# A change to a kernel

A Trainium2 kernel in raw Bass. Each change is traced through the code before it is run; then its result is given, and at the end why.

## The inputs

From the reference program:

~~~python
D_MODEL = 1024
BATCH = 1
SEQ = 512
DEPTH = 1
MIX_WIDTH = D_MODEL
MLSTM_WIDTH = D_MODEL // 2
MLSTM_HEADS = 4
MLSTM_HEAD_DIM = MLSTM_WIDTH // MLSTM_HEADS
CHUNK = 64
CONV_WIDTH = 4
POOL_WIDTH = MIX_WIDTH - MLSTM_WIDTH
POOL_WINDOWS = (2, 4, 8, 16)
POOL_GROUP = POOL_WIDTH // len(POOL_WINDOWS)
N_IN = 4 * MLSTM_WIDTH + 2 * MLSTM_HEADS + POOL_WIDTH
MEM_LEN = 256
XATTN_HEADS = 4
XATTN_HEAD_DIM = D_MODEL // XATTN_HEADS
N_EXPERTS = 16
N_GROUPS = 4
EXPERTS_PER_GROUP = N_EXPERTS // N_GROUPS
TOP_K = 2
D_EXPERT = D_MODEL // 4
MOE_BLOCK = 128
DEEPNORM_ALPHA = (2 * DEPTH) ** 0.25
DEEPNORM_BETA = (8 * DEPTH) ** -0.25
LN_EPS = 1e-5
GRID_W = 64
CTX_LEN = 256
N_MIXERS = 3
HY_ORDER = 2
HY_FILTER_WIDTH = 64
HY_EMB_DIM = 33
HY_INNER_MLPS = 2
HY_DECAY_TARGET = 1e-2
HY_SHORT_DECAY_PCT = 0.3
HY_LONG_DECAY_PCT = 1.5
RW_HEAD_DIM = 64
RW_HEADS = D_MODEL // RW_HEAD_DIM
RW_DECAY_LORA = max(32, int(round(1.8 * D_MODEL ** 0.5 / 32)) * 32)
RW_GN_EPS = 64e-5
def setup_inputs(seed=0):
    out = dict(first_inputs(seed))
    for name, value in second_inputs(seed + 1).items():
        if name != "x":
            out[name + "_2"] = value
    return out
def setup_inputs(seed=0):
    import zlib
    import numpy as np
    out = dict(_drawn_inputs(seed))
    spreads = {}
    factors = {'b_i': 64.0,
     'head_norm_g': 4.231,
     'router_bias': 2.877,
     'ln_moe_b': 2.857,
     'hy_b_in_2': 3.639,
     'hy_conv_b_2': 3.456,
     'hy_f_b1_2': 2.795,
     'hy_f_freq_2': 8.0,
     'hy_b_out_2': 3.732,
     'pool_scale': 3.311}
    for name, (base, spread) in spreads.items():
        noise = np.random.default_rng([zlib.crc32(name.encode()), seed]).standard_normal(out[name].shape)
        drawn = base * np.exp(spread * noise) if base else spread * noise
        out[name] = __import__('jax').numpy.asarray(drawn.astype(out[name].dtype))
    for name, factor in factors.items():
        out[name] = (out[name] * factor).astype(out[name].dtype)
    return out
~~~

## The kernel

This version passes the check below. Parts that the changes do not touch are left out, as marked.

~~~python
from contextlib import ExitStack
import numpy as np
import concourse.bass as bass
from concourse import mybir
P = 128
D = 1024
KD = D // P
S = 512
ST = S // P
MEM = 256
HEADS = 4
DH = 128
# ... lines 13 to 43 left out
BASE = {}
_n = 0
for _name, _units in STREAM:
    BASE[_name] = _n
    _n += _units
UNITS = _n
HIGH = 4
MOE1_UNITS = 6 * PAIRS - 3
HYOUT_SLOT = [5, 0, 1, 4]
BY_SLOTS = [(0, 1), (4, 3)]
BACK_SLOT = 2
TURN = {name: BASE[name] - BASE["in"] for name, _ in STREAM[1:]}
HYIN_END = TURN["hyin"] + 12
IN_ORDER = (0, 1, 2, 3, 4, 5, 8, 9, 6, 7)
MOD_EARLY = 16
MOD_SUMS = 4
SPECTRUM_AT = [(2 * f + 1, 2 * f + 2) for f in range(6)] + [(13, 13), (14, 15)]
def starting_at(p):
    return [f for f, at in enumerate(SPECTRUM_AT) if at[0] == p]
def ending_at(p):
    return [f for f, at in enumerate(SPECTRUM_AT) if at[1] == p]
HY_FIRST = 3
def split_slot(n):
    if n < TURN["hyin"]:
        return n % RING
    return (n + HY_FIRST) % RING if n < HYIN_END else HYOUT_SLOT[n - HYIN_END]
def uses_through(u):
    return u + 1 + (MOE1_UNITS if u >= TURN["hyin"] else 0)
# ... lines 72 to 77 stand in the diff
FIRST_SPILL = min(p for p in range(PAIRS) if TURN_OF[p] >= NE // 2)
def first_up(p):
    return 0 if p == 0 else 6 * p - 2
VECS = [("conv", 32), ("head_g", 4), ("pool_scale", 4), ("ln_mix_g", 8), ("ln_mix_b", 8), ("ln_x_g", 8),
        ("ln_x_b", 8), ("ln_moe_g", 8), ("ln_moe_b", 8), ("mod_b", 48), ("ln_g2", 16), ("ln_b2", 16),
        ("hy_b_in", 24), ("hy_conv_w", 72), ("hy_conv_b", 24), ("hy_f_bias", 16), ("hy_b_out", 8), ("c", 8)]
VAT = {}
_n = 0
for _name, _units in VECS:
    VAT[_name] = _n
    _n += _units
NVEC = _n
TWO_PI = 6.283185307179586
PI_HI = 6.28125
PI_LO = TWO_PI - PI_HI
ROUND = 12582912.0
PI_IN = 3.1415925
QUARTERS = 4
QC = D // QUARTERS
CHUNKS = 2 * QUARTERS
HALF = S // 2
def folded_tables():
    n = 2 * S
    t, g = np.arange(HALF), np.arange(HALF)
    even = 2.0 * np.pi * (((2 * t[:, None] + 1) * (2 * g[None, :])) % (2 * n)) / (2 * n)
    odd = 2.0 * np.pi * (((2 * t[:, None] + 1) * (2 * g[None, :] + 1)) % (2 * n)) / (2 * n)
    sine = np.sin(even)
    sine[:, 0] = 1.0 - 2.0 * (t % 2)
# ... lines 106 to 148 left out
class Count:
    def __init__(self, sem):
        self.sem, self.n, self.i, self.per, self.first = sem, 0, None, 0, 0
    def at(self, more=0):
        v = self.n + more
        return v if self.i is None else v + self.i * self.per
# ... lines 155 to 162 left out
class Banks:
    def __init__(self, psum, banks, filled, emptied):
        self.psum, self.banks = psum, banks
        self.filled, self.emptied = Count(filled), Count(emptied)
    def bank(self, more=0):
        return self.psum[:, self.banks[(self.filled.n + more) % len(self.banks)], :]
def build(nc, ins, out):
    with ExitStack() as ctx:
        def sb(name, shape):
            return ctx.enter_context(nc.sbuf_tensor(name, shape, F32))
        def sem(name):
            return ctx.enter_context(nc.semaphore(name))
# ... lines 175 to 177 left out
        def part(name, shape):
            return ctx.enter_context(nc.sbuf_tensor(name, shape, F32R))
# ... lines 180 to 183 left out
        arena = under("arena", [P, 6, KD * S])
        arena_low = [part(f"arena_low{r}", [P, KD * S]) for r in range(6)]
        psum = ctx.enter_context(nc.psum_tensor("psum", [P, 8, 512], F32))
# ... lines 187 to 227 left out
        def region(r, at=0, tiles=KD, width=S):
            return arena[:, r, at:at + tiles * width].rearrange("p (k n) -> p k n", k=tiles)
        def low_region(r, at=0, tiles=KD, width=S):
            return arena_low[r][:, at:at + tiles * width].rearrange("p (k n) -> p k n", k=tiles)
        mod_in = [arena[:, 5, UNIT * b:UNIT * b + UNIT].rearrange("p (k n) -> p k n", k=KD) for b in range(2)]
        mod_in.append(ring[:, RING, :].rearrange("p (k n) -> p k n", k=KD))
        mod_in += [arena[:, 2, UNIT * b:UNIT * b + UNIT].rearrange("p (k n) -> p k n", k=KD) for b in range(2)]
        mod_sum = [scratch[:, 0, 0:COLS], scratch[:, 0, COLS:2 * COLS], arena[:, 4, 3840:4096],
# ... lines 236 to 253 left out
        arg = arena[:, 4, 0:512]
        zfeat, fw1 = arena[0:EMB, 4, 1024:1536], arena[0:EMB, 4, 768:896]
        fw2 = arena[0:HW, 4, 512:768].rearrange("p (n m) -> p n m", n=2)
# ... lines 257 to 265 left out
        def values_at(t, h):
# ... lines 267 to 269 left out
            return arena[:, r, at + h % 2:at + h % 2 + DH], arena[:, r, at:at + DH + 1]
        def values_of(h, tiles):
            at = 257 * (h // 2) + 129 * (h % 2)
            return arena[:, 3, 0:514 * tiles].rearrange("p (t n) -> p t n", t=tiles)[:, :, at:at + DH]
        def weighted(h):
            at = 512 * 4 if h % 2 == 0 else 512 * 5 + 336
            return psum.rearrange("p b n -> p (b n)")[:, at:at + 176 * ST].rearrange("p (t n) -> p t n", t=ST)
        u_pad = arena[:, 4, 0:528]
        pool_a = arena[:, 4, 528:1056]
        pool_b = arena[:, 4, 1056:1584]
        rows = [arena[0:HEADS, 4, 1584 + 512 * n:2096 + 512 * n] for n in range(4)]
# ... lines 281 to 296 left out
        x_blk = [arena[:, 4, D * r:D * r + D] for r in range(2)]
# ... lines 298 to 300 left out
        y_blk = [arena[:, 5, 6 * FE + D * r:6 * FE + D * r + D] for r in range(2)]
# ... lines 302 to 319 left out
                halves = [zf_first[:, 0:1024], zf_first[:, 1024:2048]]
            else:
                halves = [arena_low[4][:, 1024 * b:1024 * b + 1024], arena_low[4][:, 2048 + 1024 * b:3072 + 1024 * b]]
            return [a.rearrange("p (a k n) -> p a k n", a=2, k=2) for a in halves]
        by_kc = [ring[:, BY_SLOTS[b][0], :].rearrange("p (j a n) -> p j a n", j=4, a=2) for b in range(2)]
        by_ks = [ring[:, BY_SLOTS[b][1], :].rearrange("p (j a n) -> p j a n", j=4, a=2) for b in range(2)]
        k_in = [ring[:, 6 + b, :].rearrange("p (a j n) -> p a j n", a=2, j=4) for b in range(2)]
        forward_np, inverse_np = folded_tables()
        fold_const = [nc.inline_tensor(a, f"fold_table{n}").ap() for n, a in enumerate(parts_of(forward_np))]
        back_const = nc.inline_tensor(inverse_np, "back_table").ap()
        taps_np, signs_np = filter_tables()
        tap_const = [nc.inline_tensor(a, f"tap_table{n}").ap() for n, a in enumerate(parts_of(taps_np))]
        signs_const = nc.inline_tensor(signs_np, "signs").ap()
        zfeat_const = nc.inline_tensor(filter_features(), "filter_features").ap()
        window_const = nc.inline_tensor(filter_windows(), "filter_windows").ap()
        h_tok = region(5, 0, ST, D)
        x_sel_t = region(2, 1024, KD, P)
        y_sel = region(4, 2048, 1, D)
        onehot = region(4, 3072, ST, P)
        onehot_g = region(4, 3584, ST, P)
        hid2 = region(2, 2048, 1, FF)
        hid2_t = region(4, 0, FF // P, P)
        scat = scratch[:, 0, :]
        def hid2_part(n):
            return hid2[:, 0, 512 * n:512 * n + 512].rearrange("p (a j) -> p a j", a=4)
        def two_units(r):
            return ring[:, r:r + 2, :].rearrange("p a n -> p (a n)")
        moe2_slot = [two_units(BACK_SLOT), arena[:, 3, :]]
# ... lines 348 to 353 stand in the diff
        fixed = [route[:, 5, 8 + NE * n:8 + NE * n + NE] for n in range(3)] + [route[:, 5, 56:57]]
        def of_token(n):
            return route[:, 3, ST * n:ST * n + ST]
        work_t = arena[0:NE, 4, 3072:3584]
        mask_t = arena[0:NE, 4, 3584:4096]
        hy_row = scratch
        abs_sum = scratch[:, 1, 0:QC]
        signs = arena_low[5][:, 3584:3584 + QC].rearrange("p (k n) -> p k n", k=2)
        wgate_in = route[:, 0, :].rearrange("p (k n) -> p k n", k=KD)
        poolw = scratch[:, 1, :].rearrange("p (k n) -> p k n", k=4)
        ptmp = scratch
        ln_stat = scratch[:, :, 0:P]
        top8 = sb("top8", [NE, 8])
        s_arrived = [sem(f"arrived{r}") for r in range(RING)]
        s_arrived2 = [sem(f"expert_arrived{r}") for r in range(RING2)]
        s_late = [sem(f"expert_last_half{e}") for e in range(2)]
        s_used = sem("units_used")
        s_ma, s_ea = sem("act_filled"), sem("act_emptied")
        s_md, s_ed = sem("dve_filled"), sem("dve_emptied")
        s_whi, s_wlo = sem("weights_high"), sem("weights_low")
        s_bhi = sem("bank_high")
        s_fhi, s_flo = sem("features_high"), sem("features_low")
        s_const = sem("pool_consts")
        s_net = sem("network_in")
        s_vec = sem("vectors_in")
        s_wpad = sem("gate_weights_zero")
        s_tapin = sem("filter_tables_in")
        s_win = [sem(f"window_in{b}") for b in range(2)]
# ... lines 382 to 413 left out
        s_rstd = sem("rstd")
# ... lines 415 to 419 left out
        s_lnc = sem("ln_centred")
        s_lnq = sem("ln_square")
        s_lnm = sem("ln_scaled")
# ... lines 423 to 437 left out
        s_xrow = sem("token_rows_stored")
        s_xblk = [sem(f"block_in{r}") for r in range(2)]
        s_arrived1 = [sem(f"moe1_arrived{r}") for r in range(RING1)]
        s_si1 = sem("silu1")
        s_hid = sem("hidden1")
        s_yst = [sem(f"block_out{r}") for r in range(2)]
        s_back = [[sem(f"rows_back{t}_{k}") for k in range(2)] for t in range(ST)]
        s_cmb = sem("experts_summed")
        s_rowv, s_rown = sem("row_inverse_var"), sem("rows_normal")
        s_posb = sem("pos_biased")
        s_pos0 = sem("first_pos_in")
        s_rowe = sem("rows_emptied_by_dve")
        s_pos = sem("pos_in")
        s_px = sem("pos_added")
        s_uc = sem("hy_conv")
        s_tab = sem("fold_tables_in")
        s_kin = [sem(f"spectrum_in{b}") for b in range(2)]
        s_fold = sem("z_folded")
        s_tf, s_te = sem("fold_turned"), sem("fold_emptied")
        s_if, s_ie = sem("inverse_filled"), sem("inverse_emptied")
        s_by = sem("spectrum_products")
        s_fix = sem("spectrum_ends")
        s_k = sem("spectrum_summed")
        s_zb = sem("z_biased")
        s_zu = sem("z_updates")
        s_z1 = sem("z_next")
        s_hyo = [sem(f"hyout_arrived{u}") for u in range(4)]
        s_top = sem("top_ready")
# ... lines 466 to 471 stand in the diff
        def _(sp):
            used = Count(s_used)
            turn = [0]
            arrived = s_arrived
            def load(src, columns=WIDE, held=None):
                slots = len(arrived)
                slot_ = turn[0] % slots
                if used.i is not None or turn[0] >= slots:
                    sp.wait_ge(s_used, used.at(1 - slots))
                dst = moe2_slot[slot_][:, 0:columns] if arrived is s_arrived2 else ring[:, slot_, :]
                if held is None:
                    sp.dma_start(dst, src).then_inc(arrived[slot_], 16)
                else:
                    sp.dma_start(dst, src, cond=held).then_inc(arrived[slot_], 16)
                used.n += 1
                turn[0] += 1
                return slot_
            def modulation_in(u):
                b = modulation_slot(u)
                if u in (MOD_EARLY + 1, MOD_EARLY + 2):
                    sp.wait_ge(s_num, HEADS - 2 + u - MOD_EARLY)
                elif u >= 3:
                    sp.wait_ge(s_mod, u - 1 if u >= MOD_EARLY - 1 and u <= MOD_EARLY else u - 2)
                sp.dma_start(mod_in[b].rearrange("p k n -> p (k n)"), ins["stream"][BASE["mod"] + u])\
                    .then_inc(s_min[b], 16)
            half = UNIT // 2
            sp.dma_start(x[:, 0:2, :], ins["x"][:, 0:2, :]).then_inc(s_x[0], 16)
            sp.dma_start(ring[:, 0, 0:half], ins["stream"][BASE["in"]][:, 0:half]).then_inc(s_first, 16)
# ... lines 500 to 651 left out
        def _(pool):
# ... lines 653 to 665 left out
            pool.memset(arena[:, 3, 0:257 * 7].rearrange("p (i n) -> p i n", i=7)[:, :, DH:DH + 1], 1.0)\
# ... lines 667 to 720 left out
                for f in ending_at(p):
                    if f + 1 < CHUNKS:
                        fold_sum(f + 1)
            pool.wait_ge(s_place, 1)
            for r in range(2):
                pool.wait_ge(s_yst[r], 16 * (PAIRS // 2 + r))
            for t in range(ST):
                for k in range(2):
                    pool.indirect_dma_start(picked[k][:, t, :], None, y_places,
                                            bass.IndirectOffsetOnAxis(ap=place_of[:, k, t:t + 1], axis=0))\
                        .then_inc(s_back[t][k], 16)
            pool.wait_ge(s_pos0, 16)
            pool.wait_ge(s_cmb, ST)
            for t in range(2):
                at = slice(P * t, P * t + P)
                pool.wait_ge(s_ea, ROWS_BACK + 2 * t + 2)
                pool.tensor_tensor(x[:, :, at], x[:, :, at], pos_late[:, :, at], ALU.add).then_inc(s_px, 1)
            for i in range(CHUNKS):
                kc, ks = by_kc[i % 2], by_ks[i % 2]
                pool.wait_ge(s_by, i + 1)
                pool.tensor_copy(kc[0:1, 0, 1, :], ks[0:1, 0, 1, :]).then_inc(s_fix, 1)
                pool.wait_ge(s_fix, 2 * i + 1)
                pool.memset(ks[0:1, 0, :, :], 0.0).then_inc(s_fix, 1)
                pool.wait_ge(s_fix, 2 * i + 2)
                pool.tensor_tensor(kc[:, :, 0, :], kc[:, :, 0, :], ks[:, :, 1, :], ALU.subtract).then_inc(s_k, 1)
                if i < CHUNKS - 1:
                    pool.tensor_tensor(ks[:, :, 0, :], ks[:, :, 0, :], kc[:, :, 1, :], ALU.add).then_inc(s_k, 1)
            pool.wait_ge(s_ea, ROOT_ROWS + 1)
# ... lines 749 to 754 stand in the diff
            bk_d = Banks(psum, [4, 5, 6, 7], s_md, s_ed)
            unit_no = Count(s_used)
            turn = [0]
            owed = []
            arrived = s_arrived
            def begin(b):
                if b.filled.i is not None or b.filled.n >= len(b.banks):
                    pe.wait_ge(b.emptied.sem, b.filled.at(1 - len(b.banks)))
                return b.bank()
            def mm(o, lhs, rhs, start, stop, ends=None, tr=False):
                if tr:
                    ins_ = pe.transpose(o, lhs, rhs)
                else:
                    ins_ = pe.matmul(o, lhs, rhs, start=start, stop=stop)
                if ends is not None:
                    ends.filled.inc(ins_)
                elif owed:
                    ins_.then_inc(owed.pop(0), 1)
                return ins_
            def begin_next(b):
                if b.filled.n + 1 >= len(b.banks):
                    pe.wait_ge(b.emptied.sem, b.filled.at(2 - len(b.banks)))
                return b.bank(1)
            def read(b, ago=0):
                pe.wait_ge(b.emptied.sem, b.filled.at(-ago))
            def unit():
                slots = len(arrived)
                slot_ = turn[0] % slots
                turns = turn[0] // slots + 1
                v = 16 * turns if unit_no.i is None else unit_no.i * (16 * unit_no.per // slots) + 16 * turns
# ... lines 785 to 787 left out
                return moe2_slot[slot_] if arrived is s_arrived2 else ring[:, slot_, :]
# ... lines 789 to 867 left out
            ln_no = [0]
# ... lines 869 to 881 left out
            def along_rows(stat, ready=lambda: None, first=0):
                o = begin(bk_d)
                keep_busy(o, first)
                ready()
                for t in range(ST):
                    pick = ident[:, 32 * t:32 * t + 1].broadcast_to([P, P])
                    mm(o[:, P * t:P * t + P], pick, stat, True, True, bk_d if t == ST - 1 else None)
            def layer_norm(src, sq, ready, means=token_means):
                means(src, ready)
                read(bk_d)
                along_rows(ln_stat[:, 0, :])
                token_means(sq, lambda k: pe.wait_ge(s_lnq, KD * ln_no[0] + k + 1), 4, 1)
                ln_no[0] += 1
                along_rows(ln_stat[:, 1, :], lambda: pe.wait_ge(s_rstd, HEADS + ln_no[0]), 6)
# ... lines 896 to 909 left out
            note["qk"] = bk_d.filled.n
# ... lines 911 to 934 left out
            note["u"] = bk_a.filled.n
# ... lines 936 to 944 left out
            def pool_weights():
                note["pool_out"] = bk_d.filled.n
# ... lines 947 to 960 left out
            score_of = [psum[:, 0, :], psum[:, 1, P:S], psum[:, 3, 2 * P:S], psum[:, 1, 0:P]]
            def largest(h):
# ... lines 963 to 965 left out
                mm(psum[:, 2, :], pick, rows[2], True, True).then_inc(s_largest, 1)
# ... lines 967 to 982 left out
            def turned(h):
# ... lines 984 to 986 left out
                for t in range(ST):
                    ins_ = mm(psum[:, 7, P * t:P * t + P], centred[h % 2][:, t, :], ident[:], True, True, tr=True)
# ... lines 989 to 1002 left out
            bk_m = Banks(psum, [0, 1, 2, 3], s_mix, s_mixe)
# ... lines 1004 to 1029 left out
            def after_values(u):
                if u == 0:
                    pe.wait_ge(s_rstd, HEADS + ln_no[0])
                    along_rows(ln_stat[:, 1, :])
# ... lines 1034 to 1037 left out
            along_rows(ln_stat[:, 0, :])
            project(4, mem_high, mem_low, bk_a, MEM, fresh=2)
            token_means(region(5), lambda k: pe.wait_ge(s_lnq, k + 1))
            ln_no[0] += 1
# ... lines 1042 to 1044 left out
            note["scores"] = bk_d.filled.n
# ... lines 1046 to 1052 left out
            for h in range(HEADS):
# ... lines 1054 to 1064 left out
                note["o_x", h] = bk_a.filled.n
# ... lines 1066 to 1083 left out
            note["router"] = bk_a.filled.n
# ... lines 1085 to 1106 left out
            def block_turned(p):
# ... lines 1108 to 1117 left out
                note["x_blk", p] = bk_d.filled.n
            def up(p, between=lambda: None):
                o = begin(bk_d)
                pe.wait_ge(s_ed, note["x_blk", p])
# ... lines 1122 to 1135 left out
                note["up", p] = bk_d.filled.n
            def hidden_turned(p):
# ... lines 1138 to 1144 left out
                note["hid_t", p] = bk_a.filled.n
            def down(p, between=lambda: None):
                w = [unit() for _ in range(experts_of(p))]
                pe.wait_ge(s_ea, note["hid_t", p])
# ... lines 1149 to 1283 left out
            def squares_of(t):
                pe.wait_ge(s_lnq, KD * ln_no[0] + 2 * t + 2)
# ... lines 1286 to 1295 left out
            ln_no[0] += 1
            pe.wait_ge(s_ed, bk_d.filled.at(-1))
            along_rows(ln_stat[:, 0, :])
            along_rows(ln_stat[:, 1, :], lambda: pe.wait_ge(s_rstd, HEADS + ln_no[0]), 6)
            note["u_hy"] = bk_a.filled.n
            bk_t = Banks(psum, [0, 1], s_tf, s_te)
            bk_i = Banks(psum, [2, 3], s_if, s_ie)
# ... lines 1303 to 1352 left out
            note["hyout"] = bk_a.filled.n
# ... lines 1354 to 1360 left out
            along_rows(ln_stat[:, 0, :])
            keep_busy(begin(bk_a), 4)
            sums = [begin(bk_d), begin_next(bk_d)]
            for k in range(KD + 1):
                if k < KD:
                    pe.wait_ge(s_lnc, KD * ln_no[0] + k + 1)
# ... lines 1367 to 1369 left out
                if k:
                    pe.wait_ge(s_lnq, KD * ln_no[0] + k)
# ... lines 1372 to 1374 left out
            ln_no[0] += 1
# ... lines 1376 to 1383 left out
            pe.wait_ge(s_rstd, HEADS + ln_no[0])
            for t in range(ST):
                pick = ident[:, 32 * t:32 * t + 1].broadcast_to([P, P])
                mm(o[:, P * t:P * t + P], pick, ln_stat[:, 1, :], True, True, bk_a if t == ST - 1 else None)
# ... lines 1388 to 1404 left out
            note["h_rows"] = bk_a.filled.n
# ... lines 1406 to 1420 left out
            pe.wait_ge(s_ea, note["h_rows"])
            assert not owed
            arrived, turn[0] = s_arrived2, 0
            note["moe2_a"], note["moe2_d"] = bk_a.filled.n, bk_d.filled.n
            with pe.Fori(0, NE // 2) as i:
# ... lines 1426 to 1429 left out
                for b in (bk_a, bk_d):
                    if b is bk_d:
                        read(bk_d)
                    o = [b.bank(n) for n in range(4)]
                    for k in range(KD):
                        if b is bk_a and k % 2 == 0:
# ... lines 1436 to 1473 left out
                            for e in range(2):
                                mm(o[n][CAP * e:CAP * e + CAP, :], hid2_t[:, 4 * k + a, CAP * e:CAP * e + CAP],
                                   w[e][:, D * a + 512 * n:D * a + 512 * n + 512], k == 0 and a == 0,
                                   last, bk_a if last and e == 1 else None)
                    used()
                    used()
                read(bk_a)
                for n in range(KD):
                    o = begin(bk_d)
                    if owed:
                        mm(o[:, 0:1], y_sel[:, 0, P * n:P * n + P], scat[:, 0:1], True, True)
                    mm(o, y_sel[:, 0, P * n:P * n + P], scat, True, True, bk_d)
                assert not owed
                leave(entry)
            note["moe2_end"] = bk_d.filled.n
            note["stats"] = bk_a.filled.n
            stats = [begin(bk_a), begin_next(bk_a)]
            for k in range(KD + 1):
                for n, (src, done) in enumerate(((x, k), (region(3), k - 1))):
                    if done in (-1, KD):
                        continue
                    if n == 0:
                        summed(done)
                    else:
                        pe.wait_ge(s_lnq, KD * ln_no[0] + done + 1)
                    for t in range(ST):
                        last = done == KD - 1 and t == ST - 1
                        mm(stats[n][32 * t:32 * t + 32, 0:P], mean_w[:, 0:32], src[:, done, P * t:P * t + P],
# ... lines 1502 to 1508 stand in the diff
            step = Count(s_astep)
            inv_var = [0]
            ln_no = [0]
            def take():
                act.wait_ge(s_ma, bk.filled.at(1))
                o = bk.bank()
                bk.filled.n += 1
                return o
            def empty(o, dst, func=ACT.Identity, **more):
                bk.emptied.inc(act.activation(dst, o, func, **more))
            def let_go(o):
                bk.emptied.inc(act.activation(tiny[0:1, 0, 7:8], o[0:1, 0:1], ACT.Copy))
            high_parts = Count(s_whi)
            def split(units=1):
                for _ in range(units):
                    n = high_parts.n
                    if n < HYIN_END:
                        act.wait_ge(s_arrived[split_slot(n)], 16 * (n // RING + 1))
                    else:
                        act.wait_ge(s_hyo[n - HYIN_END], 16)
                    if n >= HIGH:
                        act.wait_ge(s_used, uses_through(n - HIGH))
                    high_parts.inc(act.activation(w_high[n % HIGH][:], ring[:, split_slot(n), :], ACT.Copy))
            def high(dst, src, func=ACT.Copy, **more):
                act.activation(dst, src, func, **more).then_inc(s_fhi, 1)
            def layer_norm(cen, sq, gain, shift, dst, parted=False, then=lambda k: None):
                for k in range(KD):
                    act.wait_ge(s_lnc, KD * ln_no[0] + k + 1)
# ... lines 1537 to 1539 left out
                rstd(ln_stat[:, 1, :], ln_stat[:, 1, :])
                yield
                scale_out(cen, gain, shift, dst, parted, then)
            def scale_out(cen, gain, shift, dst, parted=False, then=lambda k: None):
                for k in range(KD):
                    act.wait_ge(s_lnm, KD * ln_no[0] + k + 1)
# ... lines 1546 to 1550 left out
                ln_no[0] += 1
            def rstd(dst, src):
                inv_var[0] += 1
                act.wait_ge(s_rv, inv_var[0])
                act.activation(dst, src, ACT.Sqrt).then_inc(s_rstd, 1)
# ... lines 1556 to 1560 left out
            def modulation_products(u):
                b = modulation_slot(u)
                act.wait_ge(s_min[b], 16 * modulation_use(u))
                for k in range(KD):
                    ins_ = act.activation(mod_in[b][:, k], mod_in[b][:, k], ACT.Copy, scale=csil[:, k:k + 1])
# ... lines 1566 to 1568 left out
            act.activation(tiny[0:1, 0, 6:7], zero[0:1, :], ACT.Copy)
# ... lines 1570 to 1574 left out
            act.activation(w_high[0][:, 0:half], ring[:, 0, 0:half], ACT.Copy).then_inc(s_fwhi, 1)
# ... lines 1576 to 1579 left out
            high_parts.inc(act.activation(w_high[0][:, half:UNIT], ring[:, 0, half:UNIT], ACT.Copy))
# ... lines 1581 to 1594 left out
            for n in range(KD):
                act.wait_ge(s_ed, note["qk"] + n + 1)
# ... lines 1597 to 1604 left out
            note["v"] = bk.filled.n
# ... lines 1606 to 1646 left out
            note["acol"] = bk.emptied.at()
# ... lines 1648 to 1654 left out
            def exps(h):
# ... lines 1656 to 1658 left out
                for j in KEYS:
                    act.activation(decays[h % 2][:, j, P * j:S], psum[:, 2, P * j:S], ACT.Exp,
                                   bias=acol[:, 0, j, h:h + 1]).then_inc(s_exp, 1)
            exps(0)
            for h in range(HEADS):
                if h + 1 < HEADS:
                    exps(h + 1)
                if h == 0:
                    for g in range(4):
                        act.wait_ge(s_ed, note["pool_out"] + g + 1)
# ... lines 1669 to 1718 left out
            def exps_x(h):
                p_exp = p_exps[h % 2]
                for t in range(ST):
                    act.wait_ge(s_ed, note["scores"] + ST * h + t + 1)
# ... lines 1723 to 1746 left out
            def silu_of(p):
                held = CAP * experts_of(p)
                at = slice(P - held, P) if p == PAIRS - 1 else slice(0, held)
                act.wait_ge(s_md, note["up", p])
                o = psum[:, 4 + (note["up", p] - 1) % 4, :]
# ... lines 1752 to 1782 left out
            for p in range(1, PAIRS - 1):
# ... lines 1784 to 1786 left out
                for f in starting_at(p):
                    act.wait_ge(s_folds, 2 * f + 2)
                    act.activation(tap_parts[0], tap_fold, ACT.Copy).then_inc(s_tfh, 1)
# ... lines 1790 to 1802 left out
            for n in range(PADS):
                o = take()
                if n == PADS - 1:
                    bk.emptied.inc(act.activation(tiny[0:1, 0, 7:8], o[0:1, 0:1], ACT.Copy), PADS)
# ... lines 1807 to 1811 left out
            def normal_rows(t):
# ... lines 1813 to 1816 left out
                step.inc(act.activation(shift, shift, ACT.Copy, scale=over))
# ... lines 1818 to 1849 left out
            bk.emptied.inc(act.activation(tiny[0:1, 0, 7:8], zero[0:1, :], ACT.Copy), 4)
            rstd(ln_stat[:, 1, :], ln_stat[:, 1, :])
# ... lines 1852 to 1854 left out
            def high_of_fold(i):
                for a in range(2):
                    act.wait_ge(s_tf, 2 * i + a + 1)
                    act.activation(z_parts(i)[0][:, a], psum[:, a, :].rearrange("p (k n) -> p k n", k=2), ACT.Copy)\
# ... lines 1859 to 1868 left out
            for i in range(CHUNKS + 1):
                if i + 1 < CHUNKS:
                    high_of_fold(i + 1)
                if i:
                    order, q = (i - 1) // QUARTERS, (i - 1) % QUARTERS
                    act.wait_ge(s_fold, i)
                    for m in range(2 * q, 2 * q + 2):
                        z = u_hy[0][:, m, :]
                        act.activation(z, z, ACT.Copy, scale=z_gain[:, 8 * order + m:8 * order + m + 1]).then_inc(s_zb, 1)
# ... lines 1878 to 1891 left out
            for k in range(KD):
                act.wait_ge(s_lnc, KD * ln_no[0] + k + 1)
                act.activation(region(5)[:, k, :], region(2)[:, k, :], ACT.Square).then_inc(s_lnq, 1)
            act.activation(tiny[0:1, 0, 6:7], zero[0:1, :], ACT.Sqrt)
            rstd(ln_stat[:, 1, :], ln_stat[:, 1, :])
            rstd(of_token(1), of_token(0))
            rstd(of_token(3), of_token(3))
            act.activation(tiny[0:1, 0, 6:7], zero[0:1, :], ACT.Exp)
            empty(take(), r_rows)
            act.wait_ge(s_r0, 1)
            act.activation(route[:, 0, :], route[:, 0, :], ACT.Exp).then_inc(s_r1, 1)
            for k in range(KD):
                act.wait_ge(s_lnm, KD * ln_no[0] + k + 1)
                act.activation(x[:, k, :], region(2)[:, k, :], ACT.Identity, bias=vcol("ln_b2", k),
                               scale=vcol("ln_g2", k)).then_inc(s_lno, 1)
            ln_no[0] += 1
            for half in range(2):
                for t in range(ST):
                    empty(take().rearrange("p (k j a) -> p k a j", k=2, a=2),
                          h_tok[:, t, 512 * half:512 * half + 512].rearrange("p (k a j) -> p k a j", k=2, a=2),
                          bias=of_token(4)[:, t:t + 1], scale=of_token(3)[:, t:t + 1])
            with act.Fori(0, NE // 2) as i:
                bk.filled.enter(i, 8)
                bk.emptied.enter(i, 8)
                for n in range(4):
                    empty(take().rearrange("p (j a) -> p a j", a=4), hid2_part(n), ACT.Silu)
                for n in range(2):
                    o = take()
                    empty(o[:, 0:256], scat[:, 256 * n:256 * n + 256])
                for n in range(2):
                    empty(take(), y_sel[:, 0, 512 * n:512 * n + 512])
                bk.filled.leave(NE // 2)
                bk.emptied.leave(NE // 2)
            for k in range(KD):
                act.wait_ge(s_ed, note["moe2_end"] - KD + k + 1)
# ... lines 1927 to 1934 stand in the diff
        def _(dve):
            bk = Banks(psum, [4, 5, 6, 7], s_md, s_ed)
            step = Count(s_step)
            inv_var = [0]
            ln_no = [0]
            def take():
                dve.wait_ge(s_md, bk.filled.at(1))
                o = bk.bank()
                bk.filled.n += 1
                return o
            def done(ins_):
                bk.emptied.inc(ins_)
            def let_go(o):
                done(dve.tensor_copy(tiny[0:1, 1, 7:8], o[0:1, 0:1]))
            def after_bank():
                dve.wait_ge(s_ed, bk.emptied.at())
            def do(ins_):
                step.inc(ins_)
            def after():
                dve.wait_ge(s_step, step.at())
            def tt(dst, a, b, op):
                return dve.tensor_tensor(dst, a, b, op)
            def ts(dst, a, s1, op0, s2=None, op1=None):
                if op1 is None:
                    return dve.tensor_scalar(dst, a, s1, None, op0)
                return dve.tensor_scalar(dst, a, s1, s2, op0, op1)
            def stt(dst, a, scal, b, op0, op1):
                return dve.scalar_tensor_tensor(out=dst, in0=a, scalar=scal, in1=b, op0=op0, op1=op1)
            def inverse_var(o, dst, scale, eps):
# ... lines 1964 to 1967 left out
                dve.wait_ge(s_rstd, inv_var[0])
# ... lines 1969 to 1971 left out
            def split(units=1):
                for _ in range(units):
# ... lines 1974 to 1976 left out
                    low_parts.inc(tt(w_low[slot_][:], ring[:, slot_, :], w_high[n % HIGH][:].bitcast(F32),
                                     ALU.subtract))
            def low_of_bank(b, dst, high, n=S):
# ... lines 1980 to 1983 left out
                b.emptied.inc(tt(dst, o[:, 0:n], high.bitcast(F32), ALU.subtract))
            def low(dst, src, high):
                tiles_split[0] += 1
                dve.wait_ge(s_fhi, tiles_split[0])
                tt(dst, src, high.bitcast(F32), ALU.subtract).then_inc(s_flo, 1)
            def layer_norm(src, cen, eps=LN_EPS, between=lambda: None, inside=lambda: None, low_out=None):
                done(dve.tensor_copy(ln_stat[:, 0, :], take()[:, 0:P]))
                o = take()
                for k in range(KD):
                    tt(cen[:, k, :], src[:, k, :], o, ALU.subtract).then_inc(s_lnc, 1)
# ... lines 1994 to 1996 left out
                done(ts(ln_stat[:, 1, :], take()[:, 0:P], eps, ALU.add))
                after_bank()
                dve.reciprocal(ln_stat[:, 1, :], ln_stat[:, 1, :]).then_inc(s_rv, 1)
                inside()
                o = take()
                for k in range(KD + 2):
                    if k < KD:
                        tt(cen[:, k, :], cen[:, k, :], o, ALU.mult).then_inc(s_lnm, 1)
                    if k == KD - 1:
                        let_go(o)
                    if k >= 2 and low_out is not None:
                        low_out(k - 2)
                ln_no[0] += 1
# ... lines 2010 to 2014 left out
            tt(w_low[0][:, 0:half], ring[:, 0, 0:half], w_high[0][:, 0:half].bitcast(F32), ALU.subtract)\
# ... lines 2016 to 2019 left out
            low_parts.inc(tt(w_low[0][:, half:UNIT], ring[:, 0, half:UNIT], w_high[0][:, half:UNIT].bitcast(F32),
                             ALU.subtract))
# ... lines 2022 to 2031 left out
            def gates_rest():
                dve.wait_ge(s_gl, 1)
                do(stt(rows[1], rows[1], 0.0, rows[2], ALU.min, ALU.subtract))
# ... lines 2035 to 2037 left out
                tt(rows[0], rows[0], rows[3], ALU.subtract).then_inc(s_row, 1)
# ... lines 2039 to 2056 left out
            def network(n):
# ... lines 2058 to 2064 left out
                do(ts(r, r, ROUND, ALU.subtract))
# ... lines 2066 to 2092 left out
            for g in range(4):
                dve.wait_ge(s_ea, note["u"] + g + (1 if g < 2 else 2))
# ... lines 2095 to 2102 left out
                do(stt(pooled[:, g, :], cur[:, 16:528], 1.0 / POOLW[g], u_pad[:, 16:528], ALU.mult, ALU.subtract))
                do(tt(route[:, 0, 0:16], cur[:, 16:32], pool16[:, g, :], ALU.mult))
                after()
                tt(pooled[:, g, 0:16], route[:, 0, 0:16], u_pad[:, 16:32], ALU.subtract).then_inc(s_pool, 1)
                if g != 2:
                    split()
            dve.wait_ge(s_ea, note["v"] + 2 * ST)
# ... lines 2110 to 2117 left out
            dve.wait_ge(s_ea, note["acol"])
            def weigh(h):
                score_of = [psum[:, 0, :], psum[:, 1, P:S], psum[:, 3, 2 * P:S], psum[:, 1, 0:P]]
# ... lines 2121 to 2136 left out
            def scale(h):
# ... lines 2138 to 2147 left out
                dve.wait_ge(s_rstd, inv_var[0])
# ... lines 2149 to 2151 left out
            def gated(h):
                dve.wait_ge(s_turn, h + 1)
                stt(mixed[:, h, :], psum[:, 7, :], vcol("head_g", h), o_gate[:, h, :], ALU.mult, ALU.mult)\
# ... lines 2155 to 2172 left out
            for n in range(4):
                dve.wait_ge(s_mix, n + 1)
                stt(region(1)[:, n, :], x[:, n, :], ALPHA, psum[:, n, :], ALU.mult, ALU.add).then_inc(s_mixe, 1)
# ... lines 2176 to 2194 left out
            def low_o_x(h):
                for n in range(2 * h, 2 * h + 2):
                    dve.wait_ge(s_ea, note["o_x", h] + n % 2 + 1)
                    low(o_x_low[:, n, :], o_x[:, n, :], f_high[:, n, :])
            def shifted(h):
                if h >= 2:
                    dve.wait_ge(s_pread, h - 1)
                for t in range(ST):
# ... lines 2203 to 2205 left out
                    done(ts(p_exps[h % 2][:, t, :], o[:, 0:MEM], soft(h, t, 0), ALU.subtract))
# ... lines 2207 to 2225 left out
            dve.wait_ge(s_ea, note["router"])
# ... lines 2227 to 2319 left out
            do(tt(high_at, ends_at, spilled, ALU.subtract))
# ... lines 2321 to 2323 left out
            do(tt(shift, first64[:], high_at, ALU.subtract))
# ... lines 2325 to 2343 left out
            do(ts(upper, upper, ROUND, ALU.subtract))
# ... lines 2345 to 2377 left out
            def filter_low(f):
                dve.wait_ge(s_tfh, f + 1)
                tt(tap_parts[1], tap_fold, tap_parts[0].bitcast(F32), ALU.subtract).then_inc(s_tfl, 1)
# ... lines 2381 to 2396 left out
            def filter_folds(f):
                fwd, bwd = both_taps[:, :, 0, :], both_taps[:, :, 1, :]
                tt(even_odd[:, 0], fwd, bwd, ALU.add).then_inc(s_eo, 1)
                tt(even_odd[:, 1], fwd, bwd, ALU.subtract).then_inc(s_eo, 1)
                dve.wait_ge(s_eo, 2 * f + 2)
                tt(tap_fold[:, 1], even_odd[:, :, 0:2, :], even_odd[:, :, 2:4, :], ALU.subtract).then_inc(s_folds, 1)
# ... lines 2403 to 2412 left out
            def router_parts():
# ... lines 2414 to 2417 left out
                do(ts(bias, bias, route[:, 5, 1:2], ALU.subtract))
# ... lines 2419 to 2523 left out
            def rows_out(t, half):
                dve.wait_ge(s_ma, ROWS_BACK + 2 * t + half + 1)
                o = psum[:, (2 * t + half) % 4, :]
# ... lines 2527 to 2539 left out
            means, over, square = ln_stat[:, 0, :], ln_stat[:, 1, :], scratch[:, 0, P:2 * P]
# ... lines 2541 to 2545 left out
            done(stt(over, o[:, 0:P], MOD_EPS, square, ALU.add, ALU.subtract))
# ... lines 2547 to 2551 left out
            centre = take()
            cen = region(1)
            for k in range(KD // 2):
                tt(cen[:, k, :], x[:, k, :], centre, ALU.subtract).then_inc(s_lnc, 1)
            spread = None
            for k in range(KD + 2):
                if k >= 2:
                    low_h2(k - 2)
                if k < KD:
                    if k == 0:
                        spread = take()
                    dve.wait_ge(s_lnc, KD * ln_no[0] + k + 1)
                    tt(cen[:, k, :], cen[:, k, :], spread, ALU.mult).then_inc(s_lnm, 1)
                if k + KD // 2 < KD:
                    n = k + KD // 2
                    tt(cen[:, n, :], x[:, n, :], centre, ALU.subtract).then_inc(s_lnc, 1)
                if k == KD // 2 - 1:
                    let_go(centre)
                if k == KD - 1:
                    let_go(spread)
            ln_no[0] += 1
            split(2)
            def fold(i):
# ... lines 2575 to 2579 left out
                tt(folded[i % 2][:, :, 1, :], early, late, ALU.subtract).then_inc(s_fold, 1)
            def low_of_fold(i):
                high_, low_ = z_parts(i)
                for a in range(2):
                    dve.wait_ge(s_bhi, 2 * i + a + 1)
                    dve.tensor_tensor(low_[:, a], psum[:, a, :].rearrange("p (k n) -> p k n", k=2),
                                      high_[:, a].bitcast(F32), ALU.subtract).then_inc(s_te, 1)
            def conv_row(n):
                dst = u_hy[n // KD][:, n % KD, :]
                dve.wait_ge(s_ea, note["u_hy"] + n + 1)
# ... lines 2590 to 2618 left out
            def update(i):
                order, q = i // QUARTERS, i % QUARTERS
                for n in range(2):
                    m = 2 * q + n
                    z, o = u_hy[0][:, m, :], psum[:, 2 + n, :]
# ... lines 2624 to 2667 left out
            for n in range(KD):
                dve.wait_ge(s_ea, note["hyout"] + n + 1)
# ... lines 2670 to 2674 left out
            done(dve.tensor_copy(ln_stat[:, 0, :], take()[:, 0:P]))
            o = take()
            for k in range(KD):
                tt(region(2)[:, k, :], region(2)[:, k, :], o, ALU.subtract).then_inc(s_lnc, 1)
            let_go(o)
            ln_no[0] += 1
            done(dve.tensor_copy(token_sums[0], take()[:, 0:P]))
            o = take()
            do(ts(ln_stat[:, 1, :], o[:, 0:P], LN_EPS, ALU.add))
            done(dve.tensor_copy(token_sums[1], o[:, 0:P]))
            after()
            dve.reciprocal(ln_stat[:, 1, :], ln_stat[:, 1, :]).then_inc(s_rv, 1)
# ... lines 2687 to 2702 left out
            do(tt(spare, of_q[:, :, 1], spare, ALU.subtract))
            dve.wait_ge(s_rstd, inv_var[0])
# ... lines 2705 to 2721 left out
            do(tt(l3, l3, work, ALU.subtract))
            dve.wait_ge(s_rstd, inv_var[0])
# ... lines 2724 to 2731 left out
            tt(l3, l3, per_expert(largest), ALU.subtract).then_inc(s_r0, 1)
# ... lines 2733 to 2767 left out
            with dve.Fori(0, NE // 2) as i:
# ... lines 2769 to 2774 left out
                        ins_ = ts(x_sel_t[:, k, :], o[:, P * j:P * j + P], modp[:, 32 + k:33 + k], ALU.mult,
                                  modc[:, 24 + k:25 + k], ALU.add)
                    done(ins_)
                dve.wait_ge(s_ma, 8 * i + note["moe2_a"] + 1)
                one_hot(2 * i + 2, False)
                one_hot(2 * i, True)
                for n in range(4):
                    o = take()
                    dve.wait_ge(s_ea, 8 * i + note["moe2_a"] + n + 1)
                    done(tt(hid2_part(n), o.rearrange("p (j a) -> p a j", a=4), hid2_part(n), ALU.mult))
                for n in range(4):
                    o = take()
                    done(dve.tensor_copy(hid2_t[:, 4 * n:4 * n + 4, :], o.rearrange("p (k n) -> p k n", k=4)))
                for n in range(KD):
                    done(stt(x[:, n, :], take(), modp[:, 40 + n:41 + n], x[:, n, :], ALU.mult, ALU.add))
                bk.filled.leave(NE // 2)
                bk.emptied.leave(NE // 2)
            after_bank()
            n = note["stats"]
            first, second = [psum[:, (n + i) % 4, 0:P] for i in range(2)]
            means, over, square = ln_stat[:, 0, :], ln_stat[:, 1, :], scratch[:, 0, P:2 * P]
            dve.wait_ge(s_ma, n + 1)
            dve.tensor_copy(means, first).then_inc(s_row, 1)
            dve.wait_ge(s_row, 4)
            do(tt(square, means, means, ALU.mult))
            after()
            dve.wait_ge(s_ma, n + 2)
# ... lines 2802 to 2814 stand in the diff
    f = np.arange(S)
    n = 2 * S
    ang = 2.0 * np.pi * ((t[:, None] * f[None, :]) % n) / n
    sign = 1.0 - 2.0 * (t % 2)
    fwd = np.concatenate([np.cos(ang), np.sin(ang)], 1)
    fwd[:, S] = sign
    weight = np.where(f == 0, 1.0, 2.0) / n
    inv = np.concatenate([(np.cos(ang) * weight).T, (np.sin(ang) * 2.0 / n).T], 0)
    inv[S] = sign / n
    dft = [fwd[:, 512 * a:512 * a + 512].reshape(ST, P, 512).transpose(1, 0, 2).reshape(P, UNIT) for a in range(2)]
    dft += [inv[512 * a:512 * a + 512].reshape(4, P, S).transpose(1, 0, 2).reshape(P, UNIT) for a in range(2)]
    last = np.zeros((S, P))
    last[:, 0] = 2.0 * sign
    f32 = np.float32
    t01 = t.astype(f32) / f32(S - 1)
    bands = (EMB - 1) // 2
    freq = np.linspace(1e-4, bands - 1, bands, dtype=f32)
    angle = freq[None, :] * (f32(2.0 * np.pi) * t.astype(f32) / f32(S))[:, None]
    z = np.concatenate([t01[:, None], np.cos(angle), -np.sin(angle)], -1)
    hi, lo = np.log(1e-2) / 0.3, np.log(1e-2) / 1.5
    delta = np.linspace(lo, hi, D, dtype=f32)
    window = np.exp(-t01[:, None] * np.abs(delta)[None, :])
    window = window.reshape(ST, P, 2, 512).transpose(2, 1, 0, 3).reshape(2, P, UNIT)
    quarter = D // 4
    omega = f32(1.0) / (f32(10000.0) ** (np.arange(quarter, dtype=f32) / f32(quarter)))
    def emb(p):
        a = p.astype(f32)[:, None] * omega[None, :]
# ... lines 2842 to 2910 left out
~~~

## The check

Each version is built for the chip and then run in the instruction-level simulator with its race detector on. The run must end, and the outputs must be finite and agree with the reference within bounds. A version can fail by a data race, a semaphore race, a deadlock, NaN or inf, wrong values, a read of memory that it has not written, or a refusal by the build. The simulator fills memory that was never written with NaN and refuses most reads of bytes that still belong to an earlier tile. The race detector takes semaphore waits and drains, with what follows from them, as order. Queue order serves between TensorE's matmuls and transposes, except in the row-tile case below; on another engine it does not order a compute instruction's write after an earlier compute instruction's read, whatever the distance. It also counts as data races, when nothing orders them, two engines on one PSUM bank and 32-partition quadrant, reads included; two matmuls from different row tiles of one tiling mode into one bank and quadrant; and two Pool instructions in which different Q7 cores both read or both write the same 16 partitions, the cores being counted from each operand's start partition. A wait on an engine's compute instruction covers its earlier compute instructions. Most reads of SBUF or PSUM bytes last written under another tensor's name are refused, padding included.

## Change 1, to the kernel above

~~~diff
--- before.py
+++ after.py
@@ -72,6 +72,7 @@
 def experts_of(p):
     return 1 if p == PAIRS - 1 else 2
 ROWS_BACK = 156
+LAST_BY_POOL = (2, 4, 6)
 PADS = 3
 ROOT_ROWS = ROWS_BACK + 2 * ST + 3 * KD + KD
 TURN_OF = [0, 1, 12, 2, 8, 3, 13, 4, 9, 5, 14, 6, 10, 7, 11, 15]
@@ -348,6 +349,7 @@
         moe2_slot += [two_units(r) for r in (8, 0, 4, 6, 10)] + [arena[:, 1, :]]
         freed_by = {2: HYIN_END + 1, 3: HYIN_END + 2, 4: HYIN_END + 3}
         r_rows = arena[:, 4, 0:512]
+        last_rows_copy = arena[:, 5, 0:S]
         tab = net.rearrange("p (a k j) -> p a k j", a=2, k=KD)
         token_sums = [scratch[:, n, P:2 * P] for n in range(2)]
         token_stat = scratch[:, 0, 2 * P:4 * P]
@@ -466,6 +468,8 @@
         s_oh = sem("onehots")
         s_rtab = sem("last_router_sums")
         s_out = sem("out_stored")
+        s_devs = sem("last_deviations_copied")
+        s_lnp2 = sem("last_ln_multiplied_by_gpsimd")
         note = {}
         block = ctx.enter_context(nc.Block())
         @block.sync
@@ -749,6 +753,11 @@
             pool.wait_ge(s_aff, 1)
             for k in range(KD):
                 pool.tensor_tensor(region(2)[:, k, :], region(2)[:, k, :], r_rows, ALU.mult).then_inc(s_lnm, 1)
+            pool.wait_ge(s_devs, 1)
+            for k in LAST_BY_POOL:
+                pool.wait_ge(s_lnc, 4 * KD + k + 1)
+                pool.tensor_tensor(region(2)[:, k, :], region(2)[:, k, :], last_rows_copy, ALU.mult)\
+                    .then_inc(s_lnp2, 1)
         @block.tensor
         def _(pe):
             bk_a = Banks(psum, [0, 1, 2, 3], s_ma, s_ea)
@@ -1502,7 +1511,9 @@
                            done == 0, done == KD - 1, bk_a if last else None)
             ln_no[0] += 1
             along_rows(ln_stat[:, 0, :], lambda: pe.wait_ge(s_row, 4))
-            along_rows(ln_stat[:, 1, :], lambda: pe.wait_ge(s_rstd, HEADS + ln_no[0] + 2), 9)
+            for n in range(2):
+                along_rows(ln_stat[:, 1, :], lambda: pe.wait_ge(s_rstd, HEADS + ln_no[0] + 2), 0 if n else 3)
+            note["spread_again"] = bk_d.filled.n
         @block.scalar
         def _(act):
             bk = Banks(psum, [0, 1, 2, 3], s_ma, s_ea)
@@ -1927,8 +1938,13 @@
                 act.activation(region(3)[:, k, :], x[:, k, :], ACT.Square).then_inc(s_lnq, 1)
             act.activation(tiny[0:1, 0, 6:7], zero[0:1, :], ACT.Sqrt)
             rstd(ln_stat[:, 1, :], ln_stat[:, 1, :])
+            act.wait_ge(s_md, note["spread_again"])
+            act.activation(last_rows_copy, psum[:, 4 + (note["spread_again"] - 1) % 4, :], ACT.Copy).then_inc(s_devs, 1)
             for k in range(KD):
-                act.wait_ge(s_lnm, KD * ln_no[0] + k + 1)
+                if k in LAST_BY_POOL:
+                    act.wait_ge(s_lnp2, LAST_BY_POOL.index(k) + 1)
+                else:
+                    act.wait_ge(s_lnm, KD * ln_no[0] + k + 1 - sum(p < k for p in LAST_BY_POOL))
                 act.activation(x[:, k, :], region(2)[:, k, :], ACT.Identity, bias=vcol("ln_b2", 8 + k),
                                scale=vcol("ln_g2", 8 + k)).then_inc(s_lno, 1)
         @block.vector
@@ -2802,13 +2818,15 @@
             do(stt(over, second, LN_EPS, square, ALU.add, ALU.subtract))
             after()
             dve.reciprocal(over, over).then_inc(s_rv, 1)
-            o = take()
-            for k in range(KD):
-                tt(region(2)[:, k, :], x[:, k, :], o, ALU.subtract).then_inc(s_lnc, 1)
-            dve.wait_ge(s_lnc, KD * ln_no[0] + KD)
-            o = take()
-            for k in range(KD):
-                tt(region(2)[:, k, :], region(2)[:, k, :], o, ALU.mult).then_inc(s_lnm, 1)
+            centre, spread = take(), None
+            for k in range(KD + 3):
+                if k < KD:
+                    tt(region(2)[:, k, :], x[:, k, :], centre, ALU.subtract).then_inc(s_lnc, 1)
+                if k >= 3 and k - 3 not in LAST_BY_POOL:
+                    if spread is None:
+                        spread = take()
+                    dve.wait_ge(s_lnc, KD * ln_no[0] + k - 2)
+                    tt(region(2)[:, k - 3, :], region(2)[:, k - 3, :], spread, ALU.mult).then_inc(s_lnm, 1)
 def _constants():
     import numpy as np
     t = np.arange(S)
~~~

### Trace

1. The hunks, in order.
- Hunk 1: constant `LAST_BY_POOL = (2, 4, 6)`.
- Hunk 2: `last_rows_copy = arena[:, 5, 0:S]`, a view of existing SBUF, [128, 512] fp32.
- Hunk 3: semaphores `s_devs` and `s_lnp2`.
- Hunk 4: Pool ends with a wait on `s_devs`, then per k in 2, 4, 6 a wait on `s_lnc` and an in-place multiply of `region(2)[:, k, :]`, raising `s_lnp2`.
- Hunk 5: PE makes the deviation rows twice, into two banks of `bk_d`, `first` 9 becoming 3 and 0; it notes `spread_again`.
- Hunk 6: ACT copies the second bank into `last_rows_copy`, and picks its wait by k.
- Hunk 7: DVE interleaves subtracts and multiplies with lag 3 and skips 2, 4, 6.

2. Banks in hunk 5. Let M = `note["moe2_end"]`. The centre rows fill index M, the first deviation rows M+1, the second M+2: three different banks among 4 to 7. Does the third `begin(bk_d)` find its bank free? It waits for `b.filled.at(1 - 4)`, that is `s_ed` >= M-1. The bank's previous fill is index M-2, and its emptying brings `s_ed` to M-1, so the threshold is exact. DVE's `done(stt(x[:, n, :], take(), ...))` raises `s_ed` to M without needing the last normalisation. The fact that DVE never empties the centre and spread banks is harmless: no later fill needs them.

3. Bank collisions. DVE reads M and M+1; PE may be writing M+2 meanwhile, a different bank. ACT reads `psum[:, 4 + (note["spread_again"] - 1) % 4, :]`; the note is M+3, so the index is M+2. `begin` chose `banks[(M+2) % 4]` = 4 + (M+2) % 4, the same bank. ACT first waits `s_md` >= M+3, which the last of the four 128-column transfers raises, so all 512 columns are written. The loop does not shift the numbering, for M is an absolute count, and ACT already uses `note["moe2_end"] - KD + k + 1` that way.

4. Does the second `along_rows` read settled data? Both passes read `ln_stat[:, 1, :]` behind the same `s_rstd` wait, and no printed line rewrites it afterwards. The body of `keep_busy` is left out; a `first` of 0 is the default that `layer_norm` already passes for its first rows, and the real matmuls that follow use start=True over all four column blocks.

5. Is there a cycle of waits? DVE issues `reciprocal(over)` with `s_rv` before the centre take. ACT's `rstd` needs `s_rv`; PE's deviation rows need `s_rstd`; ACT's copy needs only PE; Pool needs the copy and `s_lnc`; ACT's k = 2 needs Pool. DVE stops at its second `take()` on k = 3, after subtracts 0 to 3, and waits for PE, which waits for nothing more from DVE. No cycle results.

6. Bytes of `arena[:, 5, 0:512]`. Region 5 held `h_tok = region(5, 0, ST, D)`, columns 0 to 4095, which ACT wrote and which, by its use as the second mixture's rows, PE reads in the expert loop. Can the copy overwrite rows still being read? ACT's wait on `s_md` >= M+3 is on a PE instruction after the whole loop, and a wait on an engine's compute instruction covers its earlier compute instructions. The expert slots are ring pairs, `arena[:, 1, :]` and `arena[:, 3, :]`, so no weight load lands there. `y_blk` also lies in region 5; Pool waited its stores through `s_yst` long before. The copy and Pool's read both go by the name `arena`, so the `arena_low` alias is not involved.

7. DVE by hand, with L = KD * ln_no. k = 0 to 2: subtracts only. k = 3: subtract 3, take spread, wait L+1, multiply 0. k = 4: wait L+2, multiply 1. k = 5: column 2 skipped. k = 6: wait L+4, multiply 3. k = 8: wait L+6, multiply 5. k = 10: wait L+8, multiply 7. The subtract of column c raises `s_lnc` to L+c+1, and the wait at k = c+3 is L+k-2 = L+c+1, so each in-place multiply follows its own subtract by semaphore. The Trainium skill's VectorE page states that the pipeline flush does not make a same-engine read after a write safe; these waits cover it.

8. ACT counts. DVE raises `s_lnm` five times. ACT waits: k = 0 gives +1, k = 1 +2, k = 3 +4-1 = 3, k = 5 +6-2 = 4, k = 7 +8-3 = 5. They match the order 0, 1, 3, 5, 7. For 2, 4, 6 it waits `s_lnp2` 1, 2, 3, raised by Pool alone.

9. Is Pool's literal `4 * KD` the right base? A smaller base than DVE's would let Pool run ahead of the subtract. Feature-major normalisations before the last: the mix one (squares waited with `k + 1`, base 0), the cross-attention one, the modulated one over `region(1)` that ends in `ln_no[0] += 1`, and the Hyena one over `region(2)`. The first mixture's normalisation appears to go by token rows (`normal_rows`, `s_rowv`, `s_rown`) and so outside `s_lnc`. That makes four and base 32. The calls of `layer_norm` themselves are left out, so the count is inferred.

10. Pool operands. All three are SBUF and start at partition 0, so each Q7 core keeps its own partitions; no PSUM is touched. Column k is DVE's until subtract k, ordered by `s_lnc` >= 32+k+1, and DVE does not touch it again. `last_rows_copy` is ordered by `s_devs`, and its value equals the spread that DVE uses.

11. `x` overwritten early? ACT now writes `x[:, 0, :]` while DVE may still subtract later columns. Subtract k reads only `x[:, k, :]`; ACT's k follows `s_lnm` or `s_lnp2`, each after that subtract. PE's mean matmuls on `x` ended before the `s_md` count ACT waited for, which also orders ACT's own square reads before its writes.

12. The removed `dve.wait_ge(s_lnc, KD * ln_no[0] + KD)` served the multiplies alone, and the per-column waits replace it. `note["spread_again"]` is set in the tensor block, which precedes the scalar one. Two semaphores are added; the total cannot be formed from the printed lines.

13. Weighing: no fault was found. The riskiest new access is Pool's multiply of `region(2)[:, k, :]`, closed by `pool.wait_ge(s_lnc, 4 * KD + k + 1)` if four normalisations come before, as the printed evidence indicates. Next is ACT's copy over `h_tok`, closed by `act.wait_ge(s_md, note["spread_again"])`. The forecast is a pass.

Verdict before the run: it passes the check (chance of passing: 88 in 100).

### Result

The version passed the check. It also gave the right result on a Trainium2 chip.

## Why change 1 passed

A near version deadlocked:

~~~text
DeadlockException: Deadlock detected!
simulate(): machine quiescent with 14 timeline(s) still parked — deadlock:
  The program has branches, so an instruction said to be still to come may never run.
  Core 0: PL is stuck at I-2014 (TensorTensor, kernel.py:759): ln_centred (Sem180) is 40 and must be >= 43. Everything found on this core that adds to it has run; DVE I-12025 (TensorTensor, kernel.py:1972) is the last in program order.
  Core 0: PE i
~~~

From that version to this one:

~~~diff
--- before.py
+++ after.py
@@ -756,5 +756,5 @@
             pool.wait_ge(s_devs, 1)
             for k in LAST_BY_POOL:
-                pool.wait_ge(s_lnc, 5 * KD + k + 1)
+                pool.wait_ge(s_lnc, 4 * KD + k + 1)
                 pool.tensor_tensor(region(2)[:, k, :], region(2)[:, k, :], last_rows_copy, ALU.mult)\
                     .then_inc(s_lnp2, 1)
~~~

The riskiest place is the absolute count in Pool's `pool.wait_ge(s_lnc, 4 * KD + k + 1)`. `s_lnc` is never reset in the printed lines, so the base must take in what the earlier normalisations left. Then each Pool multiply of `region(2)[:, k, :]` follows DVE's subtract of that column.

The near version's run fixes that base. With `5 * KD`, Pool's first wait, for k = 2, was for 43, while `ln_centred` stood at 40 with every increment found on the core already run, the last of them on DVE. The last normalisation itself contributes 8, since all eight subtracts carry `.then_inc(s_lnc, 1)`. So 32 = `4 * KD` came before it. With base 4 the Pool waits are 35, 37 and 39: each is reached exactly when DVE's subtract of column 2, 4 or 6 completes, and all lie within 40. DVE never touches those columns again.

With base 5 the wait for 43 can never be met. Pool then never raises `s_lnp2`, and ACT's `act.wait_ge(s_lnp2, LAST_BY_POOL.index(k) + 1)` has no other producer. A base below 4 would let Pool start before the subtract (not run).

The deciding rule is in the code: a wait on a running total must name a count that the total reaches or passes, and only after the wait's own producer.

The trace in hindsight. The forecast was right. Step 9 decided it: it named the literal base as the question and arrived at 32. It rested on left-out `layer_norm` calls and a guess that the first mixture's normalisation stays outside `s_lnc`; the near version's 40, less the last eight, confirms 32. Steps 4 and 6 also leaned on unprinted code, the body of `keep_busy` and the reads of `h_tok`; the pass raised no fault there. Recounting the DVE order 0, 1, 3, 5, 7, ACT's `s_lnm` waits +1 to +5 and the bank M+2 agrees with the code.

To carry over. When a change makes another engine wait on a semaphore that counts through the whole kernel, recount every earlier increment and check that the literal base lets each wait be met, and only after its own producer.
